# A change to a kernel

A Trainium2 kernel in raw Bass. Each change is traced through the code before it is run; then its result is given, and at the end why.

## The inputs

From the reference program:

~~~python
D_MODEL = 1024
BATCH = 1
SEQ = 1024
DEPTH = 2
GRID_W = 64
CTX_LEN = 256
HEAD_DIM = 64
ROPE_THETA = 10000.0
EPS = 1e-6
Q_BLOCK = 128
NEG_INF = -1e30
ATTN_SCALE = HEAD_DIM ** -0.5
A_HEADS = 8
A_KV_HEADS = 2
B_HEADS = 8
B_KV_HEADS = 2
B_WINDOW = 128
C_WIDTH = 512
C_CONV = 31
D_HEADS = 8
NA_KH = 8
NA_KW = 16
A_Q = A_HEADS * HEAD_DIM
A_KV = A_KV_HEADS * HEAD_DIM
B_Q = B_HEADS * HEAD_DIM
B_KV = B_KV_HEADS * HEAD_DIM
D_W = D_HEADS * HEAD_DIM
EVEN_WIDTHS = (A_Q, A_KV, A_KV, A_Q, B_Q, B_KV, B_KV, B_Q)
ODD_WIDTHS = (C_WIDTH, C_WIDTH, C_WIDTH, D_W, D_W, D_W, D_W)
EVEN_IN = sum(EVEN_WIDTHS)
ODD_IN = sum(ODD_WIDTHS)
EVEN_MIX = A_Q + B_Q
ODD_MIX = C_WIDTH + D_W
DEPTH_2 = 1
CHUNK = 64
N_MIXERS = 4
GLA_HEADS = 4
GLA_DK = (D_MODEL // 2) // GLA_HEADS
GLA_DV = D_MODEL // GLA_HEADS
GLA_GATE_RANK = 16
GLA_TAU = 16.0
GLA_IN = 2 * GLA_HEADS * GLA_DK + 2 * GLA_HEADS * GLA_DV + GLA_GATE_RANK
POOL_WINDOWS = (2, 4, 8, 16)
POOL_GROUPS = len(POOL_WINDOWS)
def setup_inputs(seed=0):
    out = dict(first_inputs(seed))
    for name, value in second_inputs(seed + 1).items():
        if name != "x":
            out[name + "_2"] = value
    return out
def setup_inputs(seed=0):
    import zlib
    import numpy as np
    out = dict(_drawn_inputs(seed))
    spreads = {}
    factors = {'mod_b': 3.976,
     'norm_g': 5.072,
     'a_q_gain': 8.0,
     'a_k_gain': 8.0,
     'b_sink': 8.0,
     'c_dw_b': 8.0,
     'c_ln_g': 7.54,
     'c_ln_b': 8.0,
     'd_rpb': 8.0,
     'ffn_norm_w_2': 4.266,
     'final_norm_w_2': 2.838,
     'gla_norm_w_2': 4.95,
     'ffn_conv_b_2': 4.321}
    for name, (base, spread) in spreads.items():
        noise = np.random.default_rng([zlib.crc32(name.encode()), seed]).standard_normal(out[name].shape)
        drawn = base * np.exp(spread * noise) if base else spread * noise
        out[name] = __import__('jax').numpy.asarray(drawn.astype(out[name].dtype))
    for name, factor in factors.items():
        out[name] = (out[name] * factor).astype(out[name].dtype)
    return out
~~~

## The kernel

This version passes the check below. Parts that the changes do not touch are left out, as marked.

~~~python
from contextlib import ExitStack
import concourse.bass as bass
from concourse import mybir
from concourse.alu_op_type import AluOpType as ALU
ACT = mybir.ActivationFunctionType
F32 = mybir.dt.float32
AX_X = mybir.AxisListType.X
P = 128
LAT, CTX, D = 1024, 256, 1024
TOK = LAT + CTX
KT = D // P
BANK = 512
# ... lines 13 to 15 left out
WSLOTS = 4
# ... lines 17 to 20 left out
GRID = 64
D_LOCAL = 10 * GRID
D_BASE = [0, 0, 0, 2, 4, 6, 8, 8]
# ... lines 24 to 30 stand in the diff
for _n, _c in STREAM:
    GBASE[_n] = NW
    NW += _c
VEC = [("c", 16), ("mod_b", 48), ("norm_g", 16), ("q_gain", 1), ("k_gain", 1), ("sink", 8), ("conv_w", 4 * CONV),
# ... lines 35 to 50 left out
DOWN_H = 8
OD_WALL = [*range(8), *range(20, 24), *range(16, 20), *range(12, 16), *range(24, 28), *range(8, 12)]
def wall_tile(g):
    i, j = g - GBASE["od"], g - GBASE["evB"]
    if 0 <= j < len(EVB_ORDER):
        return GBASE["evB"] + EVB_WALL.index(EVB_ORDER[j])
    return GBASE["od"] + OD_WALL[i] if 0 <= i < len(OD_WALL) else g
def product_tiles():
    out = [("n0", "nrm", 0), ("mod0", "mod", 0)]
    for ph in ("evA", "evB"):
# ... lines 61 to 85 left out
PARTS = [(k, c, n) for k in range(KT) for c, n in ((0, 512), (512, 512), (LAT, CTX))]
# ... lines 87 to 89 left out
    first = [sum(sizes[:g]) for g in range(len(sizes) + 1)]
# ... lines 91 to 112 left out
def program(nc, wall, wdown, wglr, wgate2, vec, xl_in, xc_in, consts, ropes, bmask, dmask, rpb, out):
    with ExitStack() as ctx:
        def sb(name, shape):
            return ctx.enter_context(nc.sbuf_tensor(name, shape, F32))
        def sem(name):
            return ctx.enter_context(nc.semaphore(name))
        XL = sb("x_lat", [P, KT, LAT])
        XC = sb("x_ctx", [P, KT * CTX])
        XCv = XC[:, :].rearrange("p (k n) -> p k n", k=KT)
        CST = sb("consts", [P, 3 * P])
        IDENT, ONES, BONES = CST[:, 0:P], CST[:, P:2 * P], CST[:, 2 * P:3 * P]
        V = sb("vectors", [P, NV])
        SC = sb("silu_c", [P, KT, 2])
        MOD = sb("modulation", [P, 2, 24, 2])
        MA = sb("mod_scale", [P, 2, KT, 2])
        GQ = sb("q_gain_scaled", [P, 1])
        ST = sb("softmax_stats", [P, 4, 4, 8])
# ... lines 130 to 135 left out
        ps = ctx.enter_context(nc.psum_tensor("ps", [P, 8 * BANK], F32))
        def area(off, *shape):
            n = 1
            for x in shape:
                n *= x
            assert off + n <= ARENA, (off, n)
            v = A[:, off:off + n]
            if len(shape) == 2:
                v = v.rearrange("p (a b) -> p a b", a=shape[0])
            return v
        def vcol(name, i=0, n=1):
            return V[:, VOFF[name] + i:VOFF[name] + i + n]
        W = area(0, WSLOTS, KT * P).rearrange("p s (k m) -> p s k m", k=KT)
        H = area(4096, KT, TOK)
# ... lines 150 to 158 left out
        CG = area(18552, 4, LAT)
        DQ = area(22648, 4, LAT)
        DK = area(26744, 4, TOK)
        DV = area(31864, TOK // P, 512)
        DG = area(36984, 4, LAT)
        HG = area(4096, KT, LAT)
        GQT = area(12288, 4, LAT)
        GKT = area(16384, 4, LAT)
# ... lines 167 to 180 left out
        ACTV = area(12288, DOWN_K, LAT)
# ... lines 182 to 191 left out
        DOWN_A = [[eighth(XFLAT[:, 4096 + 1024 * i:4096 + 1024 * (i + 1)]) for i in range(4)],
                  [eighth(area(34816 + 1024 * i, 1024)) for i in range(4)]]
        DOWN_S1, DOWN_S2, DOWN_S4 = eighth(area(39936, 1024)), eighth(area(38912, 1024)), eighth(XC[:, 0:1024])
        DOWN_R = [v.rearrange("p (k m) -> p k m", k=DOWN_K - 2 * DOWN_H)
# ... lines 196 to 206 left out
        def NRS(ph):
            return {"n0": RS, "n1": RS, "n2": area(12288, LAT), "n3": area(17408, LAT), "n4": area(14336, LAT),
                    "n5": area(39936, LAT)}[ph]
        RT = ST[:, 0].rearrange("p a b -> p (a b)")
# ... lines 211 to 220 left out
        EV_IN = (H[:, 0:4, 0:512], H[:, 0:4, 512:LAT], H[:, 4:8, 0:512], H[:, 4:8, 512:LAT])
# ... lines 222 to 229 left out
        def od_pair(q):
# ... lines 231 to 234 left out
            dst = {"dq": DQ, "cg": CG, "dg": DG, "dk": DK}[kind]
# ... lines 236 to 242 left out
        def kq_pair(j):
            dst = GKT if j < 2 else GQT
            return dst[:, j % 2 * 2, :], dst[:, j % 2 * 2 + 1, :]
        def up_ffn(m):
# ... lines 247 to 256 stand in the diff
        ps_free = [sem(f"product_slot{i}_free") for i in range(2)]
        dve_done = sem("dve_step")
        act_done = sem("act_step")
# ... lines 260 to 269 stand in the diff
        silu_c = sem("silu_c_ready")
        mod_ready = sem("modulation_ready")
        late_mod_read = sem("late_modulation_sums_read")
        rows_in_sbuf = sem("modulation_rows_in_sbuf")
        x_done = sem("residual_written")
        sq_ready = sem("squares_ready")
        sq_used = sem("squares_summed")
        ms_ready = sem("mean_square_ready")
        sd_ready = sem("root_ready")
        hn = sem("normed_ready")
        rs_small = sem("norm_reciprocals_ready")
        rs_wide = sem("norm_reciprocals_broadcast")
# ... lines 282 to 284 left out
        h_ready = sem("h_ready")
# ... lines 286 to 340 left out
        def tile(ph, kind, i=0):
            t = TINDEX[(ph, kind, i)]
            return t, slot(t)
        NORM_CTX = ("n0", "n1")
# ... lines 345 to 353 stand in the diff
        sq_order = [("n0", 8), ("evA", 5), ("n1", 8), ("ln", 4), ("n2", 8), ("n4", 8), ("n5", 8)]
        b = 0
        for name, n in sq_order:
            SQ_BASE[name] = b
            b += n
        ms_order = [("n0", 1), ("evA", 5), ("n1", 1), ("ln", 1), ("n2", 1), ("n4", 1), ("n5", 1)]
# ... lines 360 to 415 left out
        BT = [XFLAT[:, 0:HEADS * D_LOCAL], area(7680, HEADS * D_LOCAL)]
# ... lines 417 to 446 left out
            return D_BASE[qt] // 2 + tile_no if tile_no < near else QT + tile_no - near
        def d_chunk_tiles(qt, c):
# ... lines 449 to 475 stand in the diff
        LATE_T = area(SCR + 4864, 6, 2 * P)
        def late_buffer(i):
            return i % 3 if i < 8 else (i - 8) % 6
        def late_weights(i):
            if i < 8:
                g = even_weight("evB", f"L{i}")
                return W[:, ring_of(g) % WSLOTS], (w_in[ring_of(g) % WSLOTS], 16 * (ring_of(g) // WSLOTS + 1))
            i -= 8
            return area(18560 + 1024 * (i % 3), KT, P), (late_in[i % 3], 32 + 16 * (i // 3 + 1))
# ... lines 485 to 492 stand in the diff
                name = EVB_ORDER[i] if ph == "evB" else [x for x in EVB_WALL if x[0] != "L"][i]
                kind, m = name[0], int(name[1:] or 4)
# ... lines 495 to 498 left out
                key = (ph, "v", TOK // P - 1) if kind == "v" else (ph, "qk", m)
# ... lines 500 to 522 left out
        def _(sp):
            for dst, src in ((V[:, :], vec), (CST[:, :], consts)):
                sp.dma_start(dst, src).then_inc(first_loads, 16)
            def load_weight(g):
                r = ring_of(g)
                if r >= WSLOTS:
# ... lines 529 to 535 stand in the diff
                    sp.wait_ge(qk_done, 10)
                    sp.dma_start(MASK_PREV, bmask[:, 256:384]).then_inc(bmask_in, 16)
                    sp.dma_start(MASK_NEXT, bmask[:, 0:128]).then_inc(bmask_in, 16)
                    for m in range(WSLOTS):
                        load_weight(g + 4 * m)
                    sp.wait_ge(soft["B"]["mixed"], 10)
                    for m in range(KT):
                        if m < KT // 2:
                            sp.dma_start(XCv[:, 2 * m:2 * m + 2, :], xc_in[:, 2 * m:2 * m + 2, :]).then_inc(x_in[m], 16)
                            sp.dma_start(XL[:, 2 * m:2 * m + 2, :], xl_in[:, 2 * m:2 * m + 2, :]).then_inc(x_in[m], 16)
                        for i in range(3 * m, 3 * m + 3):
                            if m:
                                sp.wait_ge(late_t, 8 + 3 * m)
                            sp.dma_start(late_weights(8 + i)[0], wall[g + 4 * m + 1 + i % 3].rearrange("p (k m) -> p k m", k=KT))\
                              .then_inc(late_in[i % 3], 16)
                        if 1 <= m <= WSLOTS:
                            load_weight(g + 4 * (m + 3))
                if g == GBASE["od"] + 2:
                    sp.wait_ge(hn, 2 * KT)
                    for k in range(0, KT, 2):
                        sp.dma_start(x_store[:, k:k + 2, :], XL[:, k:k + 2, :]).then_inc(x_saved, 16)
                if g == GBASE["odO"] + WSLOTS:
                    sp.wait_ge(x_saved, 16 * (KT // 2))
                    sp.wait_ge(d_mixed, QT)
                    for k in range(0, KT, 2):
                        sp.dma_start(XL[:, k:k + 2, :], x_store[:, k:k + 2, :]).then_inc(x_in[k // 2], 16)
                if g == GBASE["gla"] + 12:
                    sp.wait_ge(x_scaled, KT)
                    for k in range(0, KT, 2):
                        sp.dma_start(x_store[:, k:k + 2, :], XL[:, k:k + 2, :]).then_inc(x_saved, 16)
                if g == GBASE["glaO"] + 2:
                    sp.wait_ge(u_u3, PAIR0["glaR"] + 4)
                    sp.dma_start(XL[:, 0:2, :], x_store[:, 0:2, :]).then_inc(x_in[0], 16)
# ... lines 569 to 583 stand in the diff
                    sp.dma_start(x_store[:, k:k + 2, :], XL[:, k:k + 2, :]).then_inc(x_saved, 16)
            def down_load(p, second, part):
                first_k, n = ((0, DOWN_H), (DOWN_H, DOWN_H), (2 * DOWN_H, DOWN_K - 2 * DOWN_H))[part]
                dst = DOWN_R[second] if part == 2 else DOWN_A[p > 0][2 * second + part]
                src = wdown[2 * p + 1 - second][:, first_k * P:(first_k + n) * P].rearrange("p (k m) -> p k m", k=n)
                sp.dma_start(dst, src).then_inc(down_in[2 if part == 2 else second], 16)
            def residual_back(k):
                sp.dma_start(XL[:, k:k + 2, :], x_store[:, k:k + 2, :]).then_inc(x_in[k // 2], 16)
# ... lines 592 to 606 left out
            for p in range(1, KT // 2):
                q = d0 + p
                if p == 1:
                    sp.wait_ge(fm_ready, UP_T // 2)
                    sp.wait_ge(down_in[0], 64)
# ... lines 612 to 635 left out
        def _(pool):
# ... lines 637 to 681 left out
            def bias(cls):
# ... lines 683 to 694 left out
                def rows(q):
                    for h in (2 * q, 2 * q + 1):
                        for half in range(2):
                            e = D_BASE[qt] - 2 * qt - half + 7 + 2
                            dst = BT[s][64 * half:64 * half + 64, h * D_LOCAL:h * D_LOCAL + n].rearrange("p (r c) -> p r c", r=r)
# ... lines 700 to 703 left out
                for q in range(4):
# ... lines 705 to 707 left out
                    for h in (2 * q, 2 * q + 1):
                        dst = BT[s][:, h * D_LOCAL:h * D_LOCAL + n]
# ... lines 710 to 834 left out
        def _(pe):
            def wait_slot(t):
                if t >= 2:
                    pe.wait_ge(ps_free[t % 2], t // 2)
            def wait_weight(g):
                pe.wait_ge(w_in[ring_of(g) % WSLOTS], 16 * (ring_of(g) // WSLOTS + 1))
            def product(key, g, rhs, chunks, k_ready=None):
                t, o = tile(*key)
                wait_weight(g)
                wait_slot(t)
                for k in range(KT):
                    if k_ready:
                        pe.wait_ge(*k_ready(k))
                    for c, n in chunks:
                        mm = pe.matmul(ps[:, o + c:o + c + n], W[:, ring_of(g) % WSLOTS, k, :], rhs(k, c, n),
                                       start=(k == 0), stop=(k == KT - 1))
                mm.then_inc(ps_ready, 1)
            def block_product(bank, weights, tokens, start):
                for k in range(4):
                    mm = pe.matmul(ps[:, bank * BANK:(bank + 1) * BANK], weights[:, k, :], tokens[:, k, :],
                                   start=(start and k == 0), stop=(k == 3), skip_group_check=True)
                return mm
            full = ((0, 512), (512, 512), (LAT, CTX))
# ... lines 858 to 870 stand in the diff
                    for b in range(blocks):
                        mm = pe.matmul(ps[:, at + 2 * b:at + 2 * b + P], src[:, b * P:(b + 1) * P], ONES,
                                       start=True, stop=True)
                return mm
            def keep_warm(at, n):
                for _ in range(n):
                    pe.matmul(ps[:, at:at + 3 * P], ONES, CST[:, 0:3 * P], start=True, stop=True)
            def over_partitions(o, r, blocks):
# ... lines 879 to 901 stand in the diff
                        mm = pe.matmul(ps[:, o + c:o + c + n], mat, sqs(j)[:, c:c + n], start=(j == 0), stop=(j == parts - 1))
# ... lines 903 to 930 stand in the diff
                    pe.wait_ge(late_mod_read, n_late[0])
                n_late[0] += 1
                for i in range(n):
                    pe.wait_ge(late_t, i0 + i + 1)
                    for a in range(2):
                        mm = pe.matmul(ps[:, TB + 4 * i + 2 * a:TB + 4 * i + 2 * a + P],
                                       LATE_T[:, late_buffer(i0 + i), a * P:(a + 1) * P], ONES, start=True, stop=True)
                    mm.then_inc(w_mod, 1)
            def product_part(key, g, rhs, at, part):
                t, o = tile(*key)
                k, c, n = part
                if at == 0:
                    wait_weight(g)
# ... lines 944 to 949 stand in the diff
                a1, a2 = [W[:, ring_of(g) % WSLOTS] for g in (g1, g2)]
                h11, _, h21, h22 = EV_IN
                bank0, bank1, bank2 = [3 * j + x for x in range(3)]
                b0, b1, b2 = ev_banks(j)
                def context_tokens(x, w, start):
                    for k in range(KT):
                        mm = pe.matmul(EV_CTX[:, x * CTX:(x + 1) * CTX], w[:, k, :], H[:, k, LAT:TOK], start=(start and k == 0),
# ... lines 957 to 962 left out
                pe.wait_ge(ps_free[j], (t_next + 1 - j) // 2)
# ... lines 964 to 982 left out
            def even_half(ph, first):
                def ssq(m):
                    t, o = tile(ph, "ssq", m)
                    wait_slot(t)
                    pe.wait_ge(sq_ready, SQ_BASE["evA"] + m + 1)
                    for c, n in full:
# ... lines 989 to 997 stand in the diff
                        late_modulation(m - 2, 2)
                gv = even_weight(ph, "v")
                wait_weight(gv)
                for i in range(TOK // P):
# ... lines 1002 to 1006 left out
                    mm.then_inc(ps_ready, 1)
# ... lines 1008 to 1012 left out
            def output_pairs(ph, t_next):
# ... lines 1014 to 1019 left out
                q0 = PAIR0[ph]
# ... lines 1021 to 1121 left out
            def soft_attention(ph, at, tail_part, tail_parts):
# ... lines 1123 to 1157 left out
                for i, (st, ahead) in enumerate(zip(at["plan"], at["plan"][1:] + [{}])):
# ... lines 1159 to 1175 left out
                    if "PV" in st:
# ... lines 1177 to 1183 left out
                        for kv in range(2):
                            for half in range(2):
# ... lines 1186 to 1188 left out
                                mm = pe.matmul(ps[r, o:o + 256], VE[:, kt, 64 * kv:64 * kv + 64], heads,
                                               start=(j == 0 and kv == 0), stop=(j == len(groups[g]["keys"]) - 1),
                                               skip_group_check=True)
# ... lines 1192 to 1384 left out
            t, _ = tile("gla", "glr")
# ... lines 1386 to 1397 left out
            q0 = PAIR0["gla"]
# ... lines 1399 to 1455 left out
            def r_quarter(bank, weights, tokens, k, start):
                return pe.matmul(bank, weights[:, k, :], tokens[:, k, :], start=(start and k == 0), stop=(k == 3),
                                 skip_group_check=True)
            def r_part(n):
                p, x = divmod(n, 28)
                product, k = divmod(x, 4)
# ... lines 1462 to 1622 left out
            rest = [ACTV[:, 2 * DOWN_H:, c:c + 512] for c in (0, 512)]
# ... lines 1624 to 1671 left out
        def _(act):
            count = [0]
            def link(ins):
                count[0] += 1
                ins.then_inc(act_done, 1)
                act.wait_ge(act_done, count[0])
            def ready(ph, kind, i=0):
                t, o = tile(ph, kind, i)
                act.wait_ge(ps_ready, t + 1)
                return t, o
            used = [0]
            def squares(ph):
                for k in range(KT):
                    if ph in X_BASE:
                        act.wait_ge(x_done, X_BASE[ph] + k + 1)
                    if ph == "n0":
                        act.wait_ge(x_in[k // 2], 32)
                    if k >= 3:
                        act.wait_ge(sq_used, SQU_BASE[ph] + k - 2)
                    dst = NSQ(ph, k) if k else NRS(ph)
                    if ph in NORM_CTX:
                        act.activation(dst[:, LAT:TOK], XCv[:, k, :], ACT.Square)
                    act.activation(dst[:, 0:LAT], XL[:, k, :], ACT.Square).then_inc(sq_ready, 1)
                    if ph == "n2":
                        if k >= 3:
                            act.wait_ge(fsq_used, k - 2)
                        act.activation(NSQ("n3", k) if k else NRS("n3"), XL[:, k, :], ACT.Square, scale=vcol("final_g", k))\
                           .then_inc(fsq_ready, 1)
# ... lines 1700 to 1725 stand in the diff
                    if first:
                        if m >= 2:
                            act.wait_ge(ps_ready, TINDEX[(ph, "ssq", m - 2)] + 1)
                        act.activation(QK[:, m, :], ps[:, o:o + TOK], ACT.Copy)
                        act.activation(SQ[:, m % 2, :], ps[:, o:o + TOK], ACT.Square).then_inc(sq_ready, 1)
                        act.wait_ge(sq_ready, SQ_BASE["evA"] + m + 1)
                        act.nop().then_inc(ps_free[t % 2], 1)
                        if m >= 1:
                            root("evA", m - 1, RS)
                    else:
                        act.activation(QK[:, m, :], ps[:, o:o + TOK], ACT.Copy,
                                       scale=scale_q if m < 4 else 1.0).then_inc(ps_free[t % 2], 1)
                        act.wait_ge(ps_free[t % 2], t // 2 + 1)
                        act.nop().then_inc(raw_ready, 1)
                for i in range(TOK // P):
# ... lines 1741 to 1743 left out
                    act.activation(VE[:, i, :], ps[:, o:o + P], ACT.Copy).then_inc(ps_free[t % 2], 1)
                    act.wait_ge(ps_free[t % 2], t // 2 + 1)
# ... lines 1746 to 1796 left out
            def soft_attention(at):
                ring, items = at["ring"], at["items"]
                for st, behind in zip(at["plan"] + [{}], [{}] + at["plan"]):
                    if "F" in st:
# ... lines 1801 to 1809 left out
                        act.activation(ring[n % len(ring)], ps[:, o:o + 2 * BANK], ACT.Copy).then_inc(at["filled"], 1)
# ... lines 1811 to 1819 left out
            even_half("evA", True)
            soft_attention(soft["A"])
            even_half("evB", False)
# ... lines 1823 to 1829 stand in the diff
            act.wait_ge(sig_ready, 1)
            act.nop().then_inc(ps_free[t % 2], 1)
            def finish(kind, x):
                if kind == "conv":
                    act.activation(x, x, ACT.Sigmoid).then_inc(sig_ready, 1)
                elif kind == "dq":
                    act.activation(x, x, ACT.Copy, scale=scale_q).then_inc(g_ready, 1)
                else:
                    act.activation(x, x, ACT.Silu).then_inc(g_ready, 1)
            for q in range(PAIR0["od"], PAIR0["od"] + OD_PAIRS):
# ... lines 1840 to 1845 left out
                act.activation(first[:, 0:512], ps[:, b[0]:b[0] + BANK], ACT.Copy).then_inc(u_copied, 1)
# ... lines 1847 to 1850 left out
                act.activation(first[:, 512:LAT], ps[:, b[0]:b[0] + BANK], ACT.Copy).then_inc(u_copied, 1)
# ... lines 1852 to 1854 left out
                act.activation(second[:, 0:512], ps[:, b[0]:b[0] + BANK], ACT.Copy).then_inc(u_copied, 1)
# ... lines 1856 to 1870 left out
            for i in range(TOK // P):
# ... lines 1872 to 1879 left out
                if i == 5:
                    for j in range(4):
                        act.wait_ge(ln_mul, j + 1)
                        act.activation(U[:, j, PAD:PAD + LAT], U[:, j, PAD:PAD + LAT], ACT.Silu, bias=vcol("ln_b", j),
                                       scale=vcol("ln_g", j)).then_inc(ln_act, 1)
# ... lines 1885 to 1888 left out
            t, o = tile("n2", "nrm")
            act.wait_ge(rs_wide, RS_STEP["n2"])
            act.activation(NRS("n2"), ps[:, o:o + LAT], ACT.Copy).then_inc(ps_free[t % 2], 1)
            t, _ = ready("gla", "glr")
# ... lines 1893 to 1909 left out
            def gate_chain(m):
# ... lines 1911 to 1915 left out
                act.activation(DEC[:, m, :], S01[:, 0, :].rearrange("p (c s) -> p c s", s=CHUNK)[:, :, CHUNK - 1], ACT.Exp,
                               scale=1.0 / 16)
# ... lines 1918 to 1991 left out
            for j in range(UP_PAIRS):
# ... lines 1993 to 2000 left out
                act.activation(C_FIRST[j % 2][:, 512:1024], ps[:, b0:b0 + BANK], ACT.Copy).then_inc(u_copied, 1)
# ... lines 2002 to 2004 left out
                act.activation(C_SECOND[:, 0:512], ps[:, b0:b0 + BANK], ACT.Copy).then_inc(u_copied, 1)
# ... lines 2006 to 2015 left out
        def _(dve):
            count = [0]
            def link(ins):
                count[0] += 1
                ins.then_inc(dve_done, 1)
                dve.wait_ge(dve_done, count[0])
            def ready(ph, kind, i=0):
                t, o = tile(ph, kind, i)
                dve.wait_ge(ps_ready, t + 1)
                return t, o
            def mean_square(name, i, o, t, rs, width, n):
                dve.tensor_scalar(rs, ps[:, o:o + width], 1.0 / n, EPS, ALU.mult, ALU.add).then_inc(ps_free[t % 2], 1)
                dve.wait_ge(ps_free[t % 2], t // 2 + 1)
                dve.engine_nop().then_inc(ms_ready, 1)
# ... lines 2030 to 2036 stand in the diff
                if k >= 2:
                    dve.wait_ge(sq_used, SQU_BASE[ph] + k - 1)
                dve.tensor_tensor(NRS(ph)[:, 0:w], NRS(ph)[:, 0:w], NSQ(ph, k)[:, 0:w], ALU.add).then_inc(sq_used, 1)
                if ph == "n2":
# ... lines 2041 to 2043 left out
                    dve.tensor_tensor(NRS("n3"), NRS("n3"), NSQ("n3", k), ALU.add).then_inc(fsq_used, 1)
            def input_sums(h11, h12, h21, h22, sums, done):
                t1, t2, t3, t4 = sums
                dve.tensor_tensor(t1, h12, h11, ALU.subtract).then_inc(h_sums, 1)
                dve.wait_ge(h_sums, done + 1)
                dve.tensor_tensor(t2, h22, t1, ALU.subtract).then_inc(h_sums, 1)
# ... lines 2050 to 2065 stand in the diff
                r = RT[:, 0:n]
                def sums(col):
                    return ps[:, col:col + 2 * n].rearrange("p (b d) -> p b d", d=2)[:, :, 0]
                link(dve.tensor_copy(r, sums(o + TOK)))
                link(dve.tensor_tensor(r, sums(o + TOK + 32), r, ALU.add))
                link(dve.tensor_scalar(r, r, 1.0 / D, EPS, ALU.mult, ALU.add))
                if ph == "n2":
                    r3 = RT[:, 8:16]
                    link(dve.tensor_copy(r3, sums(o + TOK + 64)))
                    link(dve.tensor_tensor(r3, sums(o + TOK + 96), r3, ALU.add))
                    link(dve.tensor_scalar(r3, r3, 1.0 / D, None, ALU.mult))
                    link(dve.scalar_tensor_tensor(r3, r, EPS, r3, ALU.mult, ALU.add))
                    r = RT[:, 0:16]
                dve.engine_nop().then_inc(ms_ready, 1)
                dve.wait_ge(sd_ready, MS_BASE[ph] + 1)
                dve.reciprocal(r, r).then_inc(rs_small, 1)
            def norm(ph, gain=None, dst=None):
                token_reciprocals(ph)
                t, o = tile(ph, "nrm")
                rs = ps[:, o:o + LAT]
                dve.wait_ge(rs_wide, RS_STEP[ph])
                for k in range(KT):
                    if ph in NORM_CTX:
                        dve.tensor_tensor(H[:, k, LAT:TOK], ps[:, o + LAT:o + TOK], XCv[:, k, :], ALU.mult)
                        dve.tensor_tensor(H[:, k, 0:LAT], rs, XL[:, k, :], ALU.mult).then_inc(hn, 1)
                    else:
                        dve.scalar_tensor_tensor(dst(k), XL[:, k, :], vcol(gain, k), rs, ALU.mult, ALU.mult).then_inc(h_ready, 1)
                if ph in NORM_CTX:
                    dve.wait_ge(hn, 2 * KT)
# ... lines 2095 to 2097 left out
            def two_norms():
# ... lines 2099 to 2105 left out
                dve.engine_nop().then_inc(ps_free[t % 2], 1)
                input_sums(*KQ_IN, KQ_T, SUMS0["gla"])
                t, o = tile("n2", "nrm")
                dve.wait_ge(ps_free[t % 2], t // 2 + 1)
# ... lines 2110 to 2131 left out
                dve.tensor_tensor(second[:, 0:512], second[:, 0:512], b3, ALU.add).then_inc(c2_read, 1)
            def finish_mod(layer, n, src):
                mb = vcol("mod_b", 24 * layer, n).unsqueeze(2).to_broadcast([P, n, 2])
# ... lines 2135 to 2145 stand in the diff
            link(dve.tensor_reduce(ROW_SUM, IDENT.rearrange("p (j c) -> p c j", j=4)[:, 0:2, :], AX_X, ALU.add))
            for k in range(KT):
                add_squares("n0", k)
            first_norm()
            n_late_d = [0]
            def late_rows(i0, n):
# ... lines 2152 to 2154 left out
                for i in range(i0, i0 + n):
# ... lines 2156 to 2158 left out
                    if i >= ahead:
                        dve.wait_ge(w_mod, MOD0 + i - ahead + 1)
                for k in range(KT):
                    for a in range(2):
# ... lines 2163 to 2167 left out
                        else:
                            dve.wait_ge(late_d, n_late_d[0] - 1)
                            ins = dve.scalar_tensor_tensor(t, x, SC[:, k, a:a + 1], t, ALU.mult, ALU.add)
# ... lines 2171 to 2184 left out
            def late_gate_rows(i):
                dve.wait_ge(w_mod, MOD0 + i + 2)
                dve.tensor_tensor(MOD[:, 0, MOD0 + i:MOD0 + i + 2, :],
                                  ps[:, TB:TB + 8].rearrange("p (m a d) -> p m a d", a=2, d=2)[:, :, :, 0],
                                  vcol("mod_b", MOD0 + i, 2).unsqueeze(2).to_broadcast([P, 2, 2]), ALU.add)\
# ... lines 2190 to 2196 stand in the diff
                    dve.wait_ge(sq_ready, SQ_BASE["evA"] + m + 1)
                    gain = GQ[:, 0:1] if m < 4 else vcol("k_gain")
                    link(dve.scalar_tensor_tensor(QK[:, m, :], QK[:, m, :], gain, RS, ALU.mult, ALU.mult))
# ... lines 2200 to 2211 left out
                if first:
                    dve.wait_ge(h_ready, KT)
# ... lines 2214 to 2372 left out
                        subtract(st["B"])
                    if "F" in st and "NB" not in st and at["sink"]:
                        maximum(st["F"])
# ... lines 2376 to 2382 stand in the diff
                    x = XL[:, tile_no, c:c + BANK]
                    block = ps[:, bank * BANK:(bank + 1) * BANK]
                    if gated is None:
                        ins = dve.tensor_tensor(x, block, x, ALU.add)
                    else:
                        ins = dve.scalar_tensor_tensor(x, block, MOD[:, gated, 16 + tile_no, 0:1], x, ALU.mult, ALU.add)
# ... lines 2389 to 2396 left out
                q0 = PAIR0[ph]
                for q in range(q0, q0 + RES_PAIRS):
                    m = 2 * (q - q0 + 1)
                    b = pair_banks(q)
                    if gated == 1:
                        dve.wait_ge(x_in[m // 2], 80)
                    if ph == "glaO":
                        dve.wait_ge(x_in[m // 2], 96)
# ... lines 2405 to 2490 left out
            def od_first_block_12(q):
                kind, first, _ = od_pair(q)
# ... lines 2493 to 2573 left out
            def head_reciprocal(h, quarter):
                dve.wait_ge(gn_sd, h + 1)
                rs = S01[:, 1, quarter * 256:(quarter + 1) * 256]
# ... lines 2577 to 2734 left out
def kernel(**inputs):
# ... lines 2736 to 2756 left out
    mod0, evb = tiles(x["mod_w"][0]), tiles(ev["b"])
    wall = np.concatenate([
# ... lines 2759 to 2793 left out
    for cls in range(5):
        qt = D_CLASS.index(cls)
        for half in range(2):
            rs = min(max(2 * qt + half - 4, 0), 8)
# ... lines 2798 to 2814 left out
~~~

## The check

Each version is built for the chip and then run in the instruction-level simulator with its race detector on. The run must end, and the outputs must be finite and agree with the reference within bounds. A version can fail by a data race, a semaphore race, a deadlock, NaN or inf, wrong values, a read of memory that it has not written, or a refusal by the build. The simulator fills memory that was never written with NaN and refuses most reads of bytes that still belong to an earlier tile.

## Change 1, to the kernel above

~~~diff
--- before.py
+++ after.py
@@ -24,7 +24,6 @@
 D_ROWS = [8, 8, 10, 10, 10, 10, 8, 8]
 D_CLASS = [0, 1, 2, 2, 2, 2, 3, 4]
 MOD0 = 16
-FIRST_X = (0, 1, 2, 3)
 STREAM = [("mod0", MOD0), ("evA", 10), ("evB", 10 + 8), ("evO", 8 + 24), ("od", 28), ("odO", 8),
           ("gla", 24), ("glaO", 8), ("up", UP_T)]
 GBASE, NW = {}, 0
@@ -247,10 +246,13 @@
             return m // 2 + (m % 2) * DOWN_K
         w_in = [sem(f"weights_in_slot{i}") for i in range(WSLOTS)]
         w_mod = sem("mod_weights_used")
-        late_in = [sem(f"mod_weights{m}_{m + 1}_and_late_weights_in") for m in (4, 6, 8)]
-        down_in = [sem(f"mod_weights{m}_{m + 1}_and_down_weights_{x}_in")
-                   for m, x in ((10, "a11_a12"), (12, "a21_a22"), (14, "rest"))]
-        mod_in = late_in + down_in
+        late_in = [sem(f"mod_weights{m}_{m + 8}_and_late_weights_in") for m in range(3)]
+        down_in = [sem(f"mod_weights{m}_{m + 8}_and_down_weights_{x}_in")
+                   for m, x in ((3, "a11_a12"), (4, "a21_a22"), (5, "rest"))]
+        rope_in = sem("mod_weights6_14_and_rope_in")
+        bmask_in = sem("mod_weights7_15_and_band_mask_in")
+        mod_in = late_in + down_in + [rope_in, bmask_in]
+        mod_cols = sem("modulation_columns_summed")
         late_t = sem("late_mod_rows_summed")
         late_d = sem("late_mod_dve_step")
         ps_ready = sem("product_ready")
@@ -260,10 +262,8 @@
         pool_done = sem("pool_step")
         first_loads = sem("vectors_and_constants_in")
         x_in = [sem(f"residual_pair{i}_in") for i in range(KT // 2)]
-        rope_in = sem("rope_in")
         table_in = sem("bias_table_expanded")
         small_in = sem("gla_small_in")
-        bmask_in = sem("band_mask_in")
         dmask_in = [sem(f"grid_mask_in{i}") for i in range(2)]
         bias_in = [[sem(f"bias_rows_in{i}_heads{2 * q}_{2 * q + 1}") for q in range(4)] for i in range(2)]
         bias_ready = sem("bias_ready")
@@ -345,9 +345,9 @@
         X_BASE = {"n1": 0, "n2": 8, "n4": 16, "n5": 24}
         G_BASE = {"dk_ctx": 0, "cg_end": 10, "od_end": 24, "gla_end": 40}
         H_READY_OUT = 32
-        RS_STEP = {"n1": 1, "n2": 2, "n4": 3, "n5": 4}
+        RS_STEP = {"n0": 1, "n1": 2, "n2": 3, "n4": 4, "n5": 5}
         SQU_BASE, b = {}, 0
-        for name, n in [("n0", 7), ("n1", 6), ("ln", 3), ("n2", 6), ("n4", 6), ("n5", 6)]:
+        for name, n in [("n0", 6), ("n1", 6), ("ln", 3), ("n2", 6), ("n4", 6), ("n5", 6)]:
             SQU_BASE[name] = b
             b += n
         SQ_BASE, HN_BASE, H_BASE = {}, {}, {}
@@ -449,27 +449,22 @@
             n = 4 if D_ROWS[qt] == 10 else 3
             return list(range(n * c, min(n * c + n, 2 * d_tiles(qt))))
         TB, OB = 6 * BANK, 7 * BANK
-        MROW = area(14336, MOD0 * P)
+        MROWS = [area(14336 + i * 2 * P, 2 * P) for i in range(2)]
         SC32 = area(20736, KT, 32)
         ROW_SUM = area(20736 + KT * 32, 2)
-        def mod_rows(m, n=1):
-            q, r = divmod(m, 4)
-            b = (TB if q == 3 else tile("mod0", "mod")[1] + q * BANK) + r * P
-            return ps[:, b:b + n * P]
+        ROWS_PS, COLS_PS = (3 * BANK, 4 * BANK), (5 * BANK, 7 * BANK)
         def ring_of(g):
             if g < MOD0:
-                return g if g < WSLOTS else None
-            r, i = g - (MOD0 - WSLOTS), g - GBASE["evO"]
+                return None
+            r, i = g - MOD0, g - GBASE["evO"]
             return r if i < 0 else r - 24 if i >= 32 else r - i + i // 4
         def in_ring_at(r):
-            g = r + (MOD0 - WSLOTS)
+            g = r + MOD0
             i = g - GBASE["evO"]
-            return r if r < WSLOTS else g if i < 0 else g + 24 if i >= 8 else GBASE["evO"] + 4 * i
+            return g if i < 0 else g + 24 if i >= 8 else GBASE["evO"] + 4 * i
         def mod_weights(m):
-            if m < WSLOTS:
-                return W[:, m], (w_in[m], 16)
-            off = 22016 + 1024 * (m - WSLOTS) if m < WSLOTS + 10 else 16384 + 1024 * (m - WSLOTS - 10)
-            return area(off, KT, P), (mod_in[(m - WSLOTS) // 2], 32)
+            off = 22016 + 1024 * m if m < 10 else 16384 + 1024 * (m - 10) if m < 14 else 39424 + 1024 * (m - 14)
+            return area(off, KT, P)
         def even_weight(ph, name):
             order = EVB_ORDER if ph == "evB" else [x for x in EVB_WALL if x[0] != "L"]
             return GBASE[ph] + order.index(name)
@@ -485,8 +480,6 @@
         def weights_done(g):
             ph = next(n for n, c in STREAM if GBASE[n] <= g < GBASE[n] + c)
             i = g - GBASE[ph]
-            if ph == "mod0":
-                return w_mod, i + 1
             if ph == "evO":
                 return ps_ready, TINDEX[(ph, "res", i // 4)] + 1
             if ph in ("evA", "evB"):
@@ -529,7 +522,15 @@
                     s, v = weights_done(in_ring_at(r - WSLOTS))
                     sp.wait_ge(s, v)
                 sp.dma_start(A[:, (r % WSLOTS) * 1024:(r % WSLOTS + 1) * 1024], wall[wall_tile(g)]).then_inc(w_in[r % WSLOTS], 16)
-            for g in range(NW):
+            for k in range(0, KT, 2):
+                sp.dma_start(XL[:, k:k + 2, :], xl_in[:, k:k + 2, :]).then_inc(x_in[k // 2], 16)
+                sp.dma_start(XCv[:, k:k + 2, :], xc_in[:, k:k + 2, :]).then_inc(x_in[k // 2], 16)
+            for k in range(KT):
+                for m in (k, KT + k):
+                    sp.dma_start(mod_weights(m), wall[wall_tile(m)].rearrange("p (k m) -> p k m", k=KT)).then_inc(mod_in[k], 16)
+                if k == 0:
+                    load_weight(MOD0)
+            for g in range(MOD0 + 1, NW):
                 if g == MOD0 + 2:
                     sp.dma_start(ROPE, ropes).then_inc(rope_in, 16)
                 if g == GBASE["evO"]:
@@ -569,15 +570,8 @@
                 if g == GBASE["glaO"] + 4:
                     for k in range(2, KT, 2):
                         sp.dma_start(XL[:, k:k + 2, :], x_store[:, k:k + 2, :]).then_inc(x_in[k // 2], 16)
-                if WSLOTS <= g < MOD0:
-                    dst, (s, _) = mod_weights(g)
-                    sp.dma_start(dst, wall[wall_tile(g)].rearrange("p (k m) -> p k m", k=KT)).then_inc(s, 16)
-                elif not 0 <= g - GBASE["evO"] < 32:
+                if not 0 <= g - GBASE["evO"] < 32:
                     load_weight(g)
-                if g in FIRST_X:
-                    k = 2 * FIRST_X.index(g)
-                    sp.dma_start(XL[:, k:k + 2, :], xl_in[:, k:k + 2, :]).then_inc(x_in[k // 2], 16)
-                    sp.dma_start(XCv[:, k:k + 2, :], xc_in[:, k:k + 2, :]).then_inc(x_in[k // 2], 16)
                 if g in (GBASE["up"], GBASE["up"] + 1, GBASE["up"] + 2, GBASE["up"] + 3):
                     k = 2 * (g - GBASE["up"])
                     sp.wait_ge(x_done, X_BASE["n4"] + k + 2)
@@ -858,13 +852,6 @@
             lat = ((0, 512), (512, 512))
             def hrow(k, c, n):
                 return H[:, k, c:c + n]
-            def first_norm_sums():
-                t, o = tile("n0", "nrm")
-                wait_slot(t)
-                pe.wait_ge(sq_used, SQU_BASE["n0"] + KT - 1)
-                for c, n in full:
-                    mm = pe.matmul(ps[:, o + c:o + c + n], ONES, NRS("n0")[:, c:c + n], start=True, stop=True)
-                mm.then_inc(ps_ready, 1)
             def token_sums(col, sums, last, blocks, used, used_at, ready, ready_at):
                 for src, s, v, at in ((sums, used, used_at, col), (last, ready, ready_at, col + 32)):
                     pe.wait_ge(s, v)
@@ -879,23 +866,26 @@
                 for b in range(blocks):
                     mm = pe.transpose(ps[:, o + b * P:o + (b + 1) * P], RT[:, r + b:r + b + 1].to_broadcast([P, P]), IDENT)
                 return mm
-            def norm_sums(ph):
+            def norm_sums(ph, between=lambda: None):
                 t, o = tile(ph, "nrm")
                 wait_slot(t)
                 blocks = (TOK if ph in NORM_CTX else LAT) // P
-                keep_warm(4 * BANK, {"n1": 2, "n2": 3, "n4": 3, "n5": 0}[ph])
+                if ph == "n0":
+                    pe.wait_ge(sq_used, 4)
+                keep_warm(4 * BANK, {"n0": 8, "n1": 2, "n2": 3, "n4": 3, "n5": 0}[ph])
                 mm = token_sums(o + TOK, NRS(ph), NSQ(ph, KT - 1), blocks, sq_used, SQU_BASE[ph] + KT - 2, sq_ready,
                                 SQ_BASE[ph] + KT)
                 if ph == "n2":
                     mm = token_sums(o + TOK + 64, NRS("n3"), NSQ("n3", KT - 1), blocks, fsq_used, KT - 2, fsq_ready, KT)
                 mm.then_inc(ps_ready, 1)
+                between()
                 pe.wait_ge(rs_small, RS_STEP[ph])
                 if ph == "n2":
                     t3, o3 = tile("n3", "nrm")
                     wait_slot(t3)
                     over_partitions(o3, 8, blocks).then_inc(ps_ready, 1)
                 over_partitions(o, 0, blocks).then_inc(rs_wide, 1)
-                keep_warm(OB, {"n1": 4, "n2": 1, "n4": 2, "n5": 0}[ph])
+                keep_warm(OB, {"n0": 0, "n1": 4, "n2": 1, "n4": 2, "n5": 0}[ph])
             def group_sums(ph, i, mat, parts, chunks, o, sqs):
                 for j in range(parts):
                     for c, n in chunks:
@@ -903,28 +893,29 @@
                 return mm
             pe.wait_ge(first_loads, 32)
             pe.wait_ge(silu_c, 2)
-            t, o = tile("mod0", "mod")
-            def row_sums(q):
-                if q == 0:
-                    pe.wait_ge(dve_done, 3)
-                pe.wait_ge(rows_in_sbuf, q + 1)
-                for m in range(4 * q, 4 * q + 4):
-                    mm = pe.matmul(ps[:, OB + 2 * m:OB + 2 * m + 2], MROW[:, m * P:(m + 1) * P], ROW_SUM, start=True, stop=True)
-                return mm
-            for m in range(MOD0):
-                if m == MOD0 // 2:
-                    first_norm_sums()
-                weights, landed = mod_weights(m)
-                pe.wait_ge(*landed)
-                for k in range(KT):
-                    r = slice(32 * (k % 4), 32 * (k % 4) + 32)
-                    mm = pe.matmul(mod_rows(m)[r, :], SC32[:, k, :], weights[:, k, :], start=(k < 4), stop=(k >= 4))
-                mm.then_inc(w_mod, 1)
-                if m >= MOD0 - 3:
-                    row_sums(m - (MOD0 - 3))
-                    keep_warm(3 * BANK, 1)
-            row_sums(MOD0 // 4 - 1).then_inc(ps_ready, 1)
-            keep_warm(3 * BANK, 3)
+            def mod_rows(k):
+                pe.wait_ge(mod_in[k], 32)
+                if k >= 2:
+                    pe.wait_ge(rows_in_sbuf, k - 1)
+                for x, m in enumerate((k, KT + k)):
+                    weights = mod_weights(m)
+                    for kk in range(KT):
+                        r = slice(32 * (kk % 4), 32 * (kk % 4) + 32)
+                        mm = pe.matmul(ps[r, ROWS_PS[k % 2] + x * P:ROWS_PS[k % 2] + (x + 1) * P], SC32[:, kk, :], weights[:, kk, :],
+                                       start=(kk < 4 and x == 0), stop=(kk >= 4), skip_group_check=True)
+                    mm.then_inc(w_mod, 1)
+            def mod_columns(k):
+                pe.wait_ge(rows_in_sbuf, k + 1)
+                if k >= 2:
+                    pe.wait_ge(mod_ready, k - 1)
+                for x in range(2):
+                    mm = pe.matmul(ps[:, COLS_PS[k % 2] + 2 * x:COLS_PS[k % 2] + 2 * x + 2], MROWS[k % 2][:, x * P:(x + 1) * P], ROW_SUM,
+                                   start=True, stop=True)
+                    if x == 0 and k == KT - 1:
+                        mm.then_inc(ps_ready, 1)
+                mm.then_inc(mod_cols, 1)
+            pe.wait_ge(dve_done, 3)
+            norm_sums("n0", lambda: [mod_rows(k) for k in range(2)])
             n_late = [0]
             def late_modulation(i0, n):
                 if n_late[0]:
@@ -944,6 +935,17 @@
                     wait_slot(t)
                 return pe.matmul(ps[:, o + c:o + c + n], W[:, ring_of(g) % WSLOTS, k, :], rhs(k, c, n),
                                  start=(k == 0), stop=(k == KT - 1), skip_group_check=True)
+            def first_projection():
+                mod_columns(0)
+                for k in range(KT):
+                    if k + 2 < KT:
+                        mod_rows(k + 2)
+                    if k + 1 < KT:
+                        mod_columns(k + 1)
+                    pe.wait_ge(h_ready, k + 1)
+                    for x in range(3 * k, 3 * k + 3):
+                        mm = product_part(("evA", "qk", 0), even_weight("evA", "q0"), hrow, x, PARTS[x])
+                mm.then_inc(ps_ready, 1)
             def gate_pair(ph, j, t_next, between):
                 q = PAIR0[ph] + j
                 g1, g2 = [even_weight(ph, f"g{2 * j + x}") for x in range(2)]
@@ -989,9 +991,10 @@
                         mm = pe.matmul(ps[:, o + c:o + c + n], BONES, SQ[:, m % 2, c:c + n], start=True, stop=True)
                     mm.then_inc(ps_ready, 1)
                 for m, name in enumerate(("q0", "q1", "q2", "q3", "k")):
-                    if first or m:
-                        product((ph, "qk", m), even_weight(ph, name), hrow, full,
-                                (lambda k: (h_ready, k + 1)) if first and m == 0 else None)
+                    if first and m == 0:
+                        first_projection()
+                    elif m:
+                        product((ph, "qk", m), even_weight(ph, name), hrow, full)
                     if first and m >= 1:
                         ssq(m - 1)
                     if not first and m in (2, 4):
@@ -1700,26 +1703,37 @@
             def root(name, i, rs):
                 act.wait_ge(ms_ready, MS_BASE[name] + i + 1)
                 act.activation(rs, rs, ACT.Sqrt).then_inc(sd_ready, 1)
+            def modulate_tile(layer, base, k):
+                act.wait_ge(hn, base + k + 1)
+                act.activation(H[:, k, LAT:TOK], H[:, k, LAT:TOK], ACT.Identity, bias=MOD[:, layer, k, 1:2],
+                               scale=MA[:, layer, k, 1:2])
+                act.activation(H[:, k, 0:LAT], H[:, k, 0:LAT], ACT.Identity, bias=MOD[:, layer, k, 0:1],
+                               scale=MA[:, layer, k, 0:1]).then_inc(h_ready, 1)
             def modulate(layer, base):
                 for k in range(KT):
-                    act.wait_ge(hn, base + k + 1)
-                    act.activation(H[:, k, LAT:TOK], H[:, k, LAT:TOK], ACT.Identity, bias=MOD[:, layer, k, 1:2],
-                                   scale=MA[:, layer, k, 1:2])
-                    act.activation(H[:, k, 0:LAT], H[:, k, 0:LAT], ACT.Identity, bias=MOD[:, layer, k, 0:1],
-                                   scale=MA[:, layer, k, 0:1]).then_inc(h_ready, 1)
+                    modulate_tile(layer, base, k)
             act.wait_ge(first_loads, 32)
             c_vectors = vcol("c", 0, 16).rearrange("p (k a) -> p k a", a=2)
             act.activation(SC[:, :, :], c_vectors, ACT.Silu).then_inc(silu_c, 1)
             act.wait_ge(dve_done, 1)
             act.activation(SC32[:, :, 0:2], c_vectors, ACT.Silu).then_inc(silu_c, 1)
             squares("n0")
-            for q in range(MOD0 // 4):
-                if q == MOD0 // 4 - 2:
-                    root("n0", 0, NRS("n0"))
-                act.wait_ge(w_mod, 4 * q + 4)
-                act.activation(MROW[:, 4 * q * P:4 * (q + 1) * P], mod_rows(4 * q, 4), ACT.Copy).then_inc(rows_in_sbuf, 1)
-            act.wait_ge(mod_ready, 1)
-            modulate(0, 0)
+            def rows_to_sbuf(k):
+                act.wait_ge(w_mod, 2 * k + 2)
+                if k >= 2:
+                    act.wait_ge(mod_cols, k - 1)
+                act.activation(MROWS[k % 2], ps[:, ROWS_PS[k % 2]:ROWS_PS[k % 2] + 2 * P], ACT.Copy).then_inc(rows_in_sbuf, 1)
+            rows_to_sbuf(0)
+            root("n0", 0, RT[:, 0:TOK // P])
+            rows_to_sbuf(1)
+            t, o = tile("n0", "nrm")
+            act.wait_ge(rs_wide, RS_STEP["n0"])
+            act.activation(NRS("n0"), ps[:, o:o + TOK], ACT.Copy).then_inc(ps_free[t % 2], 1)
+            for k in range(KT):
+                if k + 2 < KT:
+                    rows_to_sbuf(k + 2)
+                act.wait_ge(mod_ready, k + 1)
+                modulate_tile(0, 0, k)
             def even_half(ph, first):
                 for m in range(5):
                     t, o = ready(ph, "qk", m)
@@ -1823,7 +1837,7 @@
             soft_attention(soft["B"])
             squares("n1")
             root("n1", 0, RT[:, 0:TOK // P])
-            act.wait_ge(mod_ready, 2)
+            act.wait_ge(mod_ready, KT + 1)
             modulate(1, 8)
             t, o = ready("od", "cgl")
             act.activation(SG, ps[:, o:o + LAT], ACT.Sigmoid).then_inc(sig_ready, 1)
@@ -2030,7 +2044,7 @@
                 dve.wait_ge(sd_ready, MS_BASE[name] + i + 1)
                 link(dve.reciprocal(rs, rs))
             def add_squares(ph, k):
-                if k == 0 or (k == KT - 1 and ph != "n0"):
+                if k == 0 or k == KT - 1:
                     return
                 w = TOK if ph in NORM_CTX else LAT
                 dve.wait_ge(sq_ready, SQ_BASE[ph] + k + 1)
@@ -2050,16 +2064,6 @@
                 dve.wait_ge(h_sums, done + 2)
                 dve.tensor_tensor(t4, h21, t2, ALU.subtract).then_inc(h_sums, 1)
                 dve.tensor_tensor(t3, h22, h12, ALU.subtract).then_inc(h_sums, 1)
-            def first_norm():
-                t, o = ready("n0", "nrm")
-                rs = NRS("n0")
-                mean_square("n0", 0, o, t, rs, TOK, D)
-                for k in range(KT):
-                    if k == 1:
-                        first_modulation()
-                    dve.tensor_tensor(H[:, k, LAT:TOK], XCv[:, k, :], rs[:, LAT:TOK], ALU.mult)
-                    dve.tensor_tensor(H[:, k, 0:LAT], XL[:, k, :], rs[:, 0:LAT], ALU.mult).then_inc(hn, 1)
-                dve.wait_ge(hn, KT)
             def token_reciprocals(ph):
                 t, o = ready(ph, "nrm")
                 n = (TOK if ph in NORM_CTX else LAT) // P
@@ -2135,11 +2139,26 @@
                 link(dve.tensor_tensor(MOD[:, layer, 0:n, :], src, mb, ALU.add))
                 ng = vcol("norm_g", 8 * layer, 8).unsqueeze(2).to_broadcast([P, KT, 2])
                 dve.scalar_tensor_tensor(MA[:, layer], MOD[:, layer, 8:16, :], 1.0, ng, ALU.add, ALU.mult).then_inc(mod_ready, 1)
-            def first_modulation():
-                t, o = ready("mod0", "mod")
-                finish_mod(0, MOD0, ps[:, OB:OB + 2 * MOD0].rearrange("p (m a) -> p m a", a=2))
-                dve.wait_ge(mod_ready, 1)
+            def first_modulation(k):
+                both = MOD[:, 0, 0:MOD0, :].rearrange("p (x k) a -> p x k a", x=2)[:, :, k, :]
+                b = vcol("mod_b", 0, MOD0).rearrange("p (x k) -> p x k", x=2)[:, :, k:k + 1].to_broadcast([P, 2, 2])
+                dve.wait_ge(mod_cols, k + 1)
+                link(dve.tensor_tensor(both, ps[:, COLS_PS[k % 2]:COLS_PS[k % 2] + 4].rearrange("p (x a) -> p x a", x=2), b, ALU.add))
+                dve.scalar_tensor_tensor(MA[:, 0, k, :], MOD[:, 0, KT + k, :], 1.0, vcol("norm_g", k).to_broadcast([P, 2]),
+                                         ALU.add, ALU.mult).then_inc(mod_ready, 1)
+            def first_norm():
+                token_reciprocals("n0")
+                t, o = tile("n0", "nrm")
+                rs = NRS("n0")
+                dve.wait_ge(ps_free[t % 2], t // 2 + 1)
+                for k in range(KT):
+                    dve.tensor_tensor(H[:, k, LAT:TOK], XCv[:, k, :], rs[:, LAT:TOK], ALU.mult)
+                    dve.tensor_tensor(H[:, k, 0:LAT], XL[:, k, :], rs[:, 0:LAT], ALU.mult).then_inc(hn, 1)
+                    first_modulation(k)
+                t, _ = tile("mod0", "mod")
+                dve.wait_ge(mod_ready, KT)
                 dve.engine_nop().then_inc(ps_free[t % 2], 1)
+                dve.wait_ge(hn, KT)
             link(dve.memset(SC32, 0.0))
             dve.wait_ge(first_loads, 32)
             link(dve.tensor_scalar(GQ[:, :], vcol("q_gain"), scale_q, None, ALU.mult))
@@ -2190,7 +2209,7 @@
                    .then_inc(late_mod_read, 1)
             def even_half(ph, first):
                 if first:
-                    dve.wait_ge(rope_in, 16)
+                    dve.wait_ge(rope_in, 48)
                 def qknorm(m):
                     t, o = ready(ph, "ssq", m)
                     mean_square("evA", m, o, t, RS, TOK, DH)
@@ -2376,7 +2395,7 @@
             even_half("evA", True)
             soft_attention(soft["A"])
             even_half("evB", False)
-            dve.wait_ge(bmask_in, 32)
+            dve.wait_ge(bmask_in, 64)
             soft_attention(soft["B"])
             def residual_pairs(ph, gated, next_norm):
                 def add_block(tile_no, c, bank, signal):
~~~

### Trace

1. The hunks in order.
 - `FIRST_X` is dropped.
 - Semaphores: `mod_in` becomes eight entries. `late_in` is 0–2, `down_in` 3–5, `rope_in` 6 and `bmask_in` 7. `mod_cols` is new.
 - `RS_STEP` gains `n0`, and `SQU_BASE` counts 6 for `n0`.
 - Layout: `MROWS` (two of 256 columns), `ROWS_PS` in banks 3 and 4, `COLS_PS` in banks 5 and 7. `ring_of` and `mod_weights` are re-based.
 - SP: residual loads first, then 16 mod weights, with `load_weight(MOD0)` among them.
 - PE: `norm_sums("n0")`, `mod_rows`, `mod_columns`, `first_projection`.
 - ACT: `rows_to_sbuf` and per-tile modulation.
 - DVE: a new `first_norm` and `first_modulation(k)`. Waits become 48 on `rope_in`, 64 on `bmask_in` and, on ACT, `KT + 1` on `mod_ready`.

2. Ring. `ring_of(g)` was g−12 and is now g−16, so the slot modulo 4 is unchanged. Entries 16–19 have r = 0–3 and wait for nothing; `in_ring_at` inverts with g = r+16. The old mod weights no longer occupy W, so the first fills overwrite nothing. Consistent.

3. Weight areas. m = 0–9 lie at 22016–32256, m = 10–13 at 16384–20480, m = 14–15 at 39424–41472. MROWS is 14336–14848, SC32 20736–20992, ROW_SUM 20992–20994, H 4096–14336. None of these overlap. The places of RS, NSQ and ROPE, and the value of ARENA, are in left-out lines; nothing is concluded from them.

4. Square sums. `add_squares` now skips k = 0 and 7, giving six increments. The PE waits `SQU_BASE["n0"] + KT - 2` = 6 and `sq_ready` 8, then adds NRS and NSQ(7). `squares` at k = 7 waits `sq_used` 5, the last read of NSQ(5). The `n1` base of 6 agrees.

5. Norm in PSUM. `n0` is t = 0 and `mod0` t = 1, as `product_tiles` lists them first. Taking slot 0 as banks 0–2, token sums fill 1280 up to 1280+32+18+128 = 1458, below 1536. `over_partitions` writes after `rs_small` 1, which follows the DVE reads. ACT copies on `rs_wide` 1 and raises `ps_free[0]` to 1. DVE waits for that 1, and `evA qk 0` (t = 2) waits `ps_free[0]` 1. Closed.

6. Does `start=(kk < 4 and x == 0)` lose a sum? Four quadrants each take kk and kk+4. At x = 0, kk = 0–3 clears the bank's bits per quadrant. At x = 1 the columns P–2P find clear bits and overwrite, then kk = 4–7 adds. The Trainium skill's PSUM page describes this idiom: the first matmul in a bank × quadrant carries the clear, and later groups use disjoint columns. The same clear covers the bits that `keep_warm` set in bank 4, so the row sums overwrite what it left in their columns.

7. Bank and buffer reuse.
 - `mod_rows(2)` rewrites bank 3 after `rows_in_sbuf` 1, which is copy 0.
 - `rows_to_sbuf(2)` rewrites MROWS[0] after `mod_cols` 1.
 - `mod_columns(2)` rewrites bank 5 after `mod_ready` 1; its increment follows a linked read.
 - At k = 7 the counts are `rows_in_sbuf` 6, `mod_cols` 6 and `mod_ready` 6, each the item two before.
 
 PE, ACT and DVE therefore stay in different banks.

8. Is there a cycle? At PE step k, `mod_rows(k+2)` needs `rows_in_sbuf` k+1, and `mod_columns(k+1)` needs `rows_in_sbuf` k+2, made at ACT step k−1 (for k = 0, before the loop). ACT step k needs `w_mod` 2k+6, which PE step k makes, then `mod_ready` k+1. DVE gets `mod_cols` k+1 from PE step k−1. `h_ready` k+1 follows. At k = 6 and 7 the `if` guards end the lookahead. `ps_ready` goes 1 for `n0`, 2 at `mod_columns(7)`, 3 at `qk 0`, matching TINDEX. No cycle.

9. Operands. `both` and `b` are [P,2,2]; the PSUM input is four columns split (x a). `MA[:, 0, k, :]` uses `MOD[:, 0, KT + k, :]`, the scale half. Only one tensor input per DVE instruction is in PSUM. The PE waits `dve_done` 3 (memset, GQ, ROW_SUM) before reading ROW_SUM. Legal and ordered.

10. Merged semaphores, late and down groups. `late_in[i]` receives 32 from m = i and i+8, and later loads are counted from 32. The late loads sit behind `soft["B"]["mixed"]`, long after the PE wait. `bmask_in` holds 32; the mask loads sit behind `qk_done` 10, after the `mod_rows(7)` wait, and 32+32 = 64 is what DVE awaits. These are ordered.

11. Merged semaphore `rope_in`, which is `mod_in[6]`. Its increments are 16 for m = 6, 16 for m = 14, and 16 from `sp.dma_start(ROPE, ropes).then_inc(rope_in, 16)` at g = 18. Does anything hold SP before that load? After the sixteen mod loads come `load_weight(16)` (r = 0) and `load_weight(17)` (r = 1). Both skip the wait, as `r >= WSLOTS` is false. At g = 18 the ROPE load precedes `load_weight`. No wait stands between m = 14 and ROPE.

12. The reader is `pe.wait_ge(mod_in[k], 32)` at k = 6, reached only after the norm, `rows_in_sbuf` 5 and several parts of the first projection. Three loads totalling 48 can thus be in flight against a wait for 32. m = 6 plus ROPE makes 32 while m = 14 has not landed; partial engine counts can mix too. The DMA page of the Trainium skill says completion is not FIFO per issuing engine, and that two DMAs in flight sharing one semaphore can let a wait pass early. Same-queue issue therefore does not close this.

13. Could another wait cover m = 14? `mod_in[7]` counts m = 7 and 15 and is awaited later. `w_in[0]` and `w_in[1]` are awaited later, in `product_part` and `product`, and count other loads. Nothing else covers it. The DVE wait for 48 is a full total and is sound; the PE's 32 is not.

14. Weighing. The pipeline, PSUM banks and counts hold on the printed lines. The remaining fault is the wait for 32 on `rope_in`, which different increments can meet because ROPE is issued with no ordering after that wait. The values would probably still be right if loads happen to land in order, so the expected report is a semaphore race rather than wrong numbers. The forecast is a failure by semaphore race, with some doubt over how strictly the detector treats loads of one queue.

Verdict before the run: it fails with a semaphore race (chance of passing: 24 in 100).

### Result

The version failed with a semaphore race.

~~~text
SemaphoreRace: PE (I-1752) waits for semaphore $111 mod_weights6_14_and_rope_in >= 32, which can be met by SP (I-75) (incremented it to 16), SP (I-76) (incremented it to 32) and also by SP (I-76) (incremented it to 32), SP (I-80) (incremented it to 48): on hardware the wait may pass after either.
~~~

## Trying a fix

Steps 11 to 13 found this fault. In the message I-75 and I-76 are the loads of m = 6 and m = 14, and I-80 is the ROPE load, which can stand in for either within PE's wait for 32. Ordering ROPE after that wait cures it; `w_mod` 16 supplies this.

~~~diff
--- before.py
+++ after.py
@@ -532,5 +532,6 @@
                     load_weight(MOD0)
             for g in range(MOD0 + 1, NW):
-                if g == MOD0 + 2:
+                if g == MOD0 + 4:
+                    sp.wait_ge(w_mod, MOD0)
                     sp.dma_start(ROPE, ropes).then_inc(rope_in, 16)
                 if g == GBASE["evO"]:
~~~

PE raises `w_mod` to 16 in `mod_rows(7)`, after its waits for 32 on `mod_in[6]` and `mod_in[7]`, so the ROPE increment follows both. Ring entries 16 to 19 are issued before SP waits, and `mod_rows(7)` needs no later load, so no cycle appears. DVE still awaits all 48. The other merged semaphores already have ordered later loads. The main risk is a second fault in the left-out areas or waits, hidden by this first report. Chance of passing: 84 in 100.

The patched version passed the check.

The pass confirms that the shared count was the only fault the check reports; the patched version was not run on a chip. The patch cures it but adds more order than needed. `w_mod` 14, or a wait for 32 on `rope_in` itself, would do, and 16 also holds ROPE behind `mod_rows(7)`. The message shows I-80 in the place of I-75 only; that it can also take the place of I-76 follows from the DMA rule, not from the message. That the other merged groups are ordered rests partly on left-out lines.

## Why change 1 failed

The deciding rule is on the Trainium skill's DMA page: completion is not FIFO per issuing engine, and two DMAs in flight on one semaphore can pass a wait early. A chip could therefore read stale modulation weights (not run). In the original kernel `rope_in` counted only the ROPE load, so no wait for weights could be met by it.

The trace in hindsight. The forecast was right. Steps 11 and 12 decided it. Recounting finds two slips that leave the verdict standing. Step 11 places `load_weight(16)` after the sixteen mod loads. The lines `if k == 0:` and `load_weight(MOD0)` issue it right after m = 0 and m = 8, and only `load_weight(17)` follows m = 15. Step 13 says that the `w_in` waits in `product_part` come later. The weight of `q0` is awaited there at PE step 0 (`if at == 0:`), before `mod_rows(6)` at PE step 4. That wait counts another load, issued before m = 14, so it still does not cover m = 14. Step 12's example leaves m = 14 missing, where the message's second way leaves m = 6 missing, by the same arithmetic.

Step 10 names the down group but argues only the late and mask groups; the guards on the down loads and the increments of `qk_done` are in left-out lines. The patched version's pass, with only the ROPE load moved and held, settles for the check the doubts on those groups, the layout and the pipeline. Step 14's remark that the values would probably be right was a guess, not run.

To carry over. When several DMA loads share one semaphore, list every increment that can be in flight at each wait, and order any increment beyond the awaited total, by a wait on the issuer, after that wait or after the increments it counts; same-queue issue does not order DMA completions.
